# Layer-0 norm, sample-window arithmetic and PE/DMA issue-order edges in the two-layer decoder kernel

A Trainium2 kernel in Tile, reviewed for correctness before it was run.

## The reference

~~~python
import math
import jax, jax.numpy as jnp
from jax import lax
import numpy as np
D_MODEL = 1024
BATCH = 1
SEQ = 1024
DEPTH = 2
DEC_BATCH = 8
DEC_SEQ = 4
PAST_LEN = 2048
PAGE_SIZE = 128
N_A_LAYERS = DEPTH // 2
N_B_LAYERS = DEPTH - N_A_LAYERS
POOL_WINDOWS = (2, 4, 8, 16)
N_POOL_GROUPS = len(POOL_WINDOWS)
POOL_CH = D_MODEL // N_POOL_GROUPS
POOL_BUF = max(POOL_WINDOWS) - 1
HEAD_DIM = 64
ATTN_WINDOWS = (128, 512, 2048)
ATTN_DILATIONS = (1, 4, 16)
N_ATTN_GROUPS = len(ATTN_WINDOWS)
KV_PER_GROUP = 2
Q_PER_KV = 3
HEADS_PER_GROUP = KV_PER_GROUP * Q_PER_KV
N_Q_HEADS = N_ATTN_GROUPS * HEADS_PER_GROUP
N_KV_HEADS = N_ATTN_GROUPS * KV_PER_GROUP
Q_WIDTH = N_Q_HEADS * HEAD_DIM
KV_WIDTH = N_KV_HEADS * HEAD_DIM
KV_WINDOW = max(ATTN_WINDOWS)
Q_BLOCK = 128
ROPE_THETA = 10000.0
D_FF = 4 * D_MODEL
EPS = 1e-6
kernel_name = "yoco_pool_dilated_swa_decoder_step"
def _rmsnorm(x, g):
    xf = x.astype(jnp.float32)
    y = xf * lax.rsqrt(jnp.mean(xf * xf, axis=-1, keepdims=True) + EPS) * g.astype(jnp.float32)
    return y.astype(x.dtype)
def _rope(x, pos):
    inv = ROPE_THETA ** (-jnp.arange(0, HEAD_DIM, 2, dtype=jnp.float32) / HEAD_DIM)
    ang = pos.astype(jnp.float32)[:, None] * inv[None, :]
    cos = jnp.cos(ang)[None, :, None, :]
    sin = jnp.sin(ang)[None, :, None, :]
    xf = x.astype(jnp.float32)
    x1, x2 = xf[..., : HEAD_DIM // 2], xf[..., HEAD_DIM // 2:]
    return jnp.concatenate([x1 * cos - x2 * sin, x2 * cos + x1 * sin], axis=-1).astype(x.dtype)
def _pool_mix(u, buf, start_pos, w_pool, pool_scale):
    B, T, D = u.shape
    P = buf.shape[1]
    ue = jnp.concatenate([buf, u], axis=1).astype(jnp.float32)
    cs = jnp.concatenate([jnp.zeros((B, 1, D), jnp.float32), jnp.cumsum(ue, axis=1)], axis=1)
    cs = cs.reshape(B, P + T + 1, N_POOL_GROUPS, POOL_CH)
    hi = P + 1 + jnp.arange(T)
    pos = start_pos + jnp.arange(T)
    means = []
    for g, w in enumerate(POOL_WINDOWS):
        lo = jnp.maximum(hi - w, 0)
        cnt = jnp.minimum(w, pos + 1).astype(jnp.float32)
        means.append((cs[:, hi, g] - cs[:, lo, g]) / cnt[None, :, None])
    mean = jnp.stack(means, axis=2)
    pooled = (mean - u.reshape(B, T, N_POOL_GROUPS, POOL_CH).astype(jnp.float32)).astype(u.dtype)
    y = jnp.einsum('btgc,gce->btge', pooled, w_pool).reshape(B, T, D)
    return y * pool_scale
def _dilated_group_attn(q, k, v, key_offset, window, dilation):
    B, Tq = q.shape[0], q.shape[1]
    qb = math.gcd(Tq, Q_BLOCK)
    nb = Tq // qb
    steps = jnp.arange(window // dilation + 1) * dilation
    scale = HEAD_DIM ** -0.5
    def block(args):
        qi, start = args
        kpos = start + key_offset + jnp.arange(qb)[:, None] - steps[None, :]
        valid = kpos >= 0
        kpos = jnp.maximum(kpos, 0)
        kg = k[:, kpos]
        vg = v[:, kpos]
        s = jnp.einsum('bqgrd,bqkgd->bqgrk', qi, kg, preferred_element_type=jnp.float32) * scale
        s = jnp.where(valid[None, :, None, None, :], s, -jnp.inf)
        lse = jax.nn.logsumexp(s, axis=-1)
        p = jnp.exp(s - lse[..., None]).astype(vg.dtype)
        o = jnp.einsum('bqgrk,bqkgd->bqgrd', p, vg)
        return o, lse
    qs = jnp.swapaxes(q.reshape((B, nb, qb) + q.shape[2:]), 0, 1)
    starts = jnp.arange(nb) * qb
    o, lse = lax.map(block, (qs, starts))
    o = jnp.swapaxes(o, 0, 1).reshape(q.shape)
    lse = jnp.swapaxes(lse, 0, 1).reshape(q.shape[:-1])
    return o, lse
def _dilated_mixer(u, pos, k_all, v_all, key_offset, w_q, w_o):
    B, T, _ = u.shape
    q = _rope((u @ w_q).reshape(B, T, N_Q_HEADS, HEAD_DIM), pos)
    q = q.reshape(B, T, N_ATTN_GROUPS, KV_PER_GROUP, Q_PER_KV, HEAD_DIM)
    outs, lses = [], []
    for g in range(N_ATTN_GROUPS):
        kg = k_all[:, :, g * KV_PER_GROUP:(g + 1) * KV_PER_GROUP]
        vg = v_all[:, :, g * KV_PER_GROUP:(g + 1) * KV_PER_GROUP]
        o, l = _dilated_group_attn(q[:, :, g], kg, vg, key_offset, ATTN_WINDOWS[g], ATTN_DILATIONS[g])
        outs.append(o.reshape(B, T, HEADS_PER_GROUP, HEAD_DIM))
        lses.append(l.reshape(B, T, HEADS_PER_GROUP))
    alpha = jax.nn.softmax(jnp.stack(lses, axis=2), axis=2)
    o = jnp.stack(outs, axis=2) * alpha[..., None].astype(u.dtype)
    return o.reshape(B, T, Q_WIDTH) @ w_o
def _trunk(x, start_pos, pool_bufs, cache_k, cache_v, norm_gains, kv_norm_gain, w_pool, pool_scale,
           w_q, w_o, w_kv, w_up, w_down):
    B, T, _ = x.shape
    pos = start_pos + jnp.arange(T)
    new_pool = []
    k_new = v_new = k_all = v_all = None
    for layer in range(DEPTH):
        g = norm_gains[layer]
        u = _rmsnorm(x, g[0])
        if layer < N_A_LAYERS:
            buf = pool_bufs[layer]
            mix = _pool_mix(u, buf, start_pos, w_pool[layer], pool_scale[layer])
            new_pool.append(jnp.concatenate([buf, u], axis=1)[:, -POOL_BUF:])
        else:
            if layer == N_A_LAYERS:
                kv = _rmsnorm(x, kv_norm_gain) @ w_kv
                k_new = _rope(kv[..., :KV_WIDTH].reshape(B, T, N_KV_HEADS, HEAD_DIM), pos)
                v_new = kv[..., KV_WIDTH:].reshape(B, T, N_KV_HEADS, HEAD_DIM)
                k_all = jnp.concatenate([cache_k, k_new], axis=1)
                v_all = jnp.concatenate([cache_v, v_new], axis=1)
            b = layer - N_A_LAYERS
            mix = _dilated_mixer(u, pos, k_all, v_all, cache_k.shape[1], w_q[b], w_o[b])
        x = x + _rmsnorm(mix, g[1])
        h = _rmsnorm(x, g[2])
        ff = jnp.square(jax.nn.relu(h @ w_up[layer])) @ w_down[layer]
        x = x + _rmsnorm(ff, g[3])
    return x, jnp.stack(new_pool, axis=0), k_new, v_new
def setup_inputs(seed: int = 0) -> dict:
    key = jax.random.key(seed)
    ks = jax.random.split(key, 14)
    f32 = jnp.float32
    kv_buf = min(KV_WINDOW, PAST_LEN)
    nrm = lambda k, s: jax.random.normal(k, s, f32)
    return {
        "x_prompt": nrm(ks[0], (BATCH, SEQ, D_MODEL)),
        "x_sample": nrm(ks[1], (DEC_BATCH, DEC_SEQ, D_MODEL)),
        "cache_pool": nrm(ks[2], (N_A_LAYERS, DEC_BATCH, POOL_BUF, D_MODEL)),
        "cache_k": nrm(ks[3], (DEC_BATCH, kv_buf, N_KV_HEADS, HEAD_DIM)),
        "cache_v": nrm(ks[4], (DEC_BATCH, kv_buf, N_KV_HEADS, HEAD_DIM)),
        "norm_gains": 1.0 + 0.05 * nrm(ks[5], (DEPTH, 4, D_MODEL)),
        "kv_norm_gain": 1.0 + 0.05 * nrm(ks[6], (D_MODEL,)),
        "w_pool": nrm(ks[7], (N_A_LAYERS, N_POOL_GROUPS, POOL_CH, POOL_CH)) * POOL_CH ** -0.5,
        "pool_scale": 1.0 + 0.1 * nrm(ks[8], (N_A_LAYERS, D_MODEL)),
        "w_q": nrm(ks[9], (N_B_LAYERS, D_MODEL, Q_WIDTH)) * D_MODEL ** -0.5,
        "w_o": nrm(ks[10], (N_B_LAYERS, Q_WIDTH, D_MODEL)) * Q_WIDTH ** -0.5,
        "w_kv": nrm(ks[11], (D_MODEL, 2 * KV_WIDTH)) * D_MODEL ** -0.5,
        "w_up": nrm(ks[12], (DEPTH, D_MODEL, D_FF)) * D_MODEL ** -0.5,
        "w_down": nrm(ks[13], (DEPTH, D_FF, D_MODEL)) * D_FF ** -0.5,
    }
def reference(x_prompt, x_sample, cache_pool, cache_k, cache_v, norm_gains, kv_norm_gain, w_pool,
              pool_scale, w_q, w_o, w_kv, w_up, w_down):
    bp = x_prompt.shape[0]
    dt = x_prompt.dtype
    empty_pool = jnp.zeros((N_A_LAYERS, bp, 0, D_MODEL), dt)
    empty_kv = jnp.zeros((bp, 0, N_KV_HEADS, HEAD_DIM), dt)
    y_prompt, pool_prompt, k_p, v_p = _trunk(
        x_prompt, 0, empty_pool, empty_kv, empty_kv, norm_gains, kv_norm_gain, w_pool, pool_scale,
        w_q, w_o, w_kv, w_up, w_down)
    y_sample, pool_sample, k_s, v_s = _trunk(
        x_sample, PAST_LEN, cache_pool, cache_k, cache_v, norm_gains, kv_norm_gain, w_pool, pool_scale,
        w_q, w_o, w_kv, w_up, w_down)
    k_prompt = k_p[:, -KV_WINDOW:]
    v_prompt = v_p[:, -KV_WINDOW:]
    return (y_prompt, y_sample, pool_prompt, k_prompt, v_prompt, pool_sample, k_s, v_s)
_drawn_inputs = setup_inputs
def setup_inputs(seed=0):
    import zlib
    import numpy as np
    out = dict(_drawn_inputs(seed))
    spreads = {}
    factors = {}
    for name, (base, spread) in spreads.items():
        noise = np.random.default_rng([zlib.crc32(name.encode()), seed]).standard_normal(out[name].shape)
        drawn = base * np.exp(spread * noise) if base else spread * noise
        out[name] = __import__('jax').numpy.asarray(drawn.astype(out[name].dtype))
    for name, factor in factors.items():
        out[name] = (out[name] * factor).astype(out[name].dtype)
    return out
~~~

## The kernel before

This version passed the check below.

Parts that the change does not touch are left out, as marked.

~~~python
from contextlib import ExitStack
import numpy as np
import concourse.bass as bass
import concourse.tile as tile
from concourse import mybir
F32 = mybir.dt.float32
F32R = mybir.dt.float32r
AF = mybir.ActivationFunctionType
OP = mybir.AluOpType
AX = mybir.AxisListType
PSUM = bass.MemoryType.PSUM
NA, NB, TT = 544, 512, 1056
HN = (NA, NB)
PC = ((0, 0, 272), (0, 272, 272), (1, 0, 512))
END, END_POOL = ((0, 256), (256, 256)), (0, 3, 5)
EPS = 1e-6
NEG = -1e30
SCL = 0.125
POOLW = (2, 4, 8, 16)
FG = (1, 4, 16)
C_CORR, C_DM, C_DMN, C_SMP, C_SMN, C_M1, C_M2, C_SM0, C_SEL, C_ID, C_BM, C_END = (
    0, 128, 136, 138, 142, 270, 526, 782, 910, 1294, 1422, 1806)
def wf(ap):
    return ap.bitcast(F32)
class Kern:
    def __init__(self, ctx, tc, h):
        self.ctx, self.tc, self.nc, self.h = ctx, tc, tc.nc, h
        nc = self.nc
        self.xp = ctx.enter_context(tc.tile_pool(name="xp", bufs=1))
        self.cp = ctx.enter_context(tc.tile_pool(name="cp", bufs=1))
        self.rawp = ctx.enter_context(tc.tile_pool(name="rawp", bufs=2))
        self.wp = ctx.enter_context(tc.tile_pool(name="wp", bufs=3))
        self.wq, self.wn, self.wlo, self.ahead, self.wmod = None, 0, 0, 300, 4
        self.rp = ctx.enter_context(tc.tile_pool(name="rp", bufs=3))
        self.paux = ctx.enter_context(tc.tile_pool(name="paux", bufs=1, space=PSUM))
        self.pmm = ctx.enter_context(tc.tile_pool(name="pmm", bufs=2, space=PSUM))
        self.naux, self.ring, self.turn = self.aux, [self.pmm], 0
        self.op = ctx.enter_context(tc.tile_pool(name="op", bufs=1))
        self.xres = [[tc.dram_tile([128, 8, n], F32, name=f"xres{j}{i}") for i, n in enumerate(HN)] for j in range(3)]
        nc.scalar.preload_act_table_set("natural_log_exp_and_others")
    def pool(self, st, name, **k):
        return st.enter_context(self.tc.tile_pool(name=name, reuse_waits="tile", **k))
    def mm(self, i=1):
        self.turn += 1
        return self.ring[self.turn % len(self.ring)].tile([128, 512], F32, name="mm")
    def aux(self):
        return self.paux.tile([128, 512], F32, name="aux")
    def t(self, dt=F32):
        return self.tp.tile([128, NA], dt, name="t", bufs=3)
    def acc(self):
        return self.tp.tile([128, NA], F32, name="acc", bufs=self.nacc)
    def rt(self):
        return self.rp.tile([128, NA], F32, name="r")
    def first(self):
        return self.tc.high_priority()
    def mm3(self, ps, w, c, a, b, first, last):
        nc = self.nc
        c = slice(c * 128, c * 128 + 128)
        nc.tensor.matmul(out=ps, lhsT=w[0][:, c], rhs=a, start=first, stop=False)
        nc.tensor.matmul(out=ps, lhsT=w[0][:, c], rhs=b, start=False, stop=False)
        self.last = nc.tensor.matmul(out=ps, lhsT=w[1][:, c], rhs=a, start=False, stop=last)
    def split(self, hi, lo, src, eng=None):
        nc = self.nc
        nc.scalar.activation(out=hi, in_=src, func=AF.Copy)
        (eng or nc.vector).tensor_tensor(out=lo, in0=src, in1=wf(hi), op=OP.subtract)
    def behind(self, ins):
        self.tc.add_manual_dep(ins.ins, self.last.ins.name, mybir.DependencyInfo(
            mybir.DependencyClass.NoSync, mybir.DependencyReason.DATA), reason="behind")
    def load_w(self, src, gain=None, dst=None, save=None):
        nc = self.nc
        self.wn += 1
        pool = self.wq if self.wq is not None and self.wn % self.wmod == 0 else self.wp
        with self.tc.high_priority(offset=self.ahead):
            r = self.rawp.tile([128, 1024], F32, name="raw")
            nc.sync.dma_start(out=r, in_=src)
            wh, wl = dst or [pool.tile([128, 1024], F32R, name=f"w{z}") for z in "hl"]
            for (c0, c1), g in gain or []:
                v = r.rearrange("p (k c) -> p k c", k=8)[:, :, c0:c1]
                nc.gpsimd.tensor_tensor(
                    out=v, in0=v, in1=self.gn[:, g * 8:g * 8 + 8].unsqueeze(2).to_broadcast([128, 8, c1 - c0]), op=OP.mult)
            if save is not None:
                nc.gpsimd.dma_start(out=save, in_=r)
            self.split(wh, wl, r, eng=nc.gpsimd if self.wlo and self.wn % self.wlo == 0 else None)
        return wh, wl
    def gcol(self, j, k):
        return self.gn[:, j * 8 + k:j * 8 + k + 1]
    def consts(self):
        nc, h = self.nc, self.h
        self.gn = self.cp.tile([128, 96], F32, name="gn")
        nc.scalar.dma_start(out=self.gn, in_=h["gains"])
        o = self.cp.tile([128, 128], F32, name="ones32")
        nc.vector.memset(o, 1.0)
        self.ones32 = o
        self.ones = self.cp.tile([128, 128], F32R, name="ones")
        nc.vector.tensor_copy(out=self.ones, in_=o)
        self.eps = self.cp.tile([128, 1], F32, name="eps")
        nc.vector.memset(self.eps, EPS)
        self.psg = self.cp.tile([128, 8], F32, name="psg")
        nc.vector.tensor_tensor(out=self.psg, in0=self.gn[:, 72:80], in1=self.gn[:, 8:16], op=OP.mult)
    def rstd(self, out, acc, i, rs2=None, rs4=None, pcs=None):
        with self.first():
            self.rstd_(out, acc, i, rs2, rs4, pcs)
    def rstd_(self, out, acc, i, rs2, rs4, pcs=None):
        nc = self.nc
        pcs, late = pcs or self.pieces(i), pcs is not None
        n = sum(w for _, w in pcs)
        if not isinstance(acc, list):
            hi, lo = self.t(F32R), self.t(F32R)
            self.split(hi[:, :n], lo[:, :n], acc)
        d = self.t()[:, :n]
        for j, (o, w) in enumerate(pcs):
            if isinstance(acc, list):
                ps = acc[j]
            else:
                ps = self.naux()[:, :w]
                nc.tensor.matmul(out=ps, lhsT=self.ones, rhs=hi[:, o:o + w], start=True, stop=False)
                nc.tensor.matmul(out=ps, lhsT=self.ones, rhs=lo[:, o:o + w], start=False, stop=True)
            if rs4 is None:
                nc.vector.tensor_scalar(d[:, o:o + w], ps, 1.0 / 1024, EPS, op0=OP.mult, op1=OP.add)
            else:
                nc.vector.scalar_tensor_tensor(out=d[:, o:o + w], in0=ps, scalar=1.0 / 1024, in1=rs4[:, o:o + w],
                                               op0=OP.mult, op1=OP.mult)
        r, t = self.t()[:, :n], self.t()[:, :n]
        if rs4 is not None and not late:
            nc.vector.tensor_scalar(d, d, EPS, None, op0=OP.add)
        nc.scalar.activation(out=r, in_=d, func=AF.Ln, bias=self.eps if late else 0.0)
        if late:
            nc.vector.tensor_scalar(out[:, :n], d, EPS, None, op0=OP.add)
            d = out[:, :n]
        nc.scalar.activation(out=r, in_=r, func=AF.Exp, scale=-0.5)
        nc.scalar.activation(out=t, in_=r, func=AF.Square)
        if rs2 is not None:
            nc.vector.tensor_tensor(out=r, in0=r, in1=rs2, op=OP.mult)
        nc.vector.scalar_tensor_tensor(out=t, in0=t, scalar=-0.5, in1=d, op0=OP.mult, op1=OP.mult)
        nc.vector.scalar_tensor_tensor(out=out[:, :n], in0=t, scalar=1.5, in1=r, op0=OP.add, op1=OP.mult)
    def sumsq(self, acc, src, n, k, scale=1.0, eng=None):
        nc = self.nc
        if k == 0:
            nc.scalar.activation(out=acc, in_=src, func=AF.Square, scale=scale)
        else:
            s = self.t()[:, :n]
            nc.scalar.activation(out=s, in_=src, func=AF.Square, scale=scale)
            (eng or nc.gpsimd).tensor_tensor(out=acc, in0=acc, in1=s, op=OP.add)
    def pesum(self, src, i, pool):
        nc = self.nc
        ps = self.sums(i, pool)
        for k in range(8):
            s = self.t()[:, :HN[i]]
            nc.scalar.activation(out=s, in_=src(k), func=AF.Square)
            self.pe_add(ps, s, i, k == 0, k == 7)
        return ps
    def sums(self, i, pool):
        return [pool.tile([128, 512], F32, name="sum")[:, :w] for _, w in self.pieces(i)]
    def pe_add(self, ps, s, i, first, last):
        for j, (o, w) in enumerate(self.pieces(i)):
            self.nc.tensor.matmul(out=ps[j], lhsT=self.ones32, rhs=s[:, o:o + w], start=first, stop=last)
    def pieces(self, i):
        return ((0, 272), (272, 272)) if i == 0 else ((0, 512),)
    def layer0(self, sl, st):
        nc, h, tc = self.nc, self.h, self.tc
        X = self.X = [None, None]
        XL = self.XL = [None, None]
        pa = self.pool(sl, "l0a", bufs=1)
        pb = self.pool(st, "l0b", bufs=1, side="right")
        pq = self.pool(st, "l0q", bufs=2, space=PSUM, side="right")
        self.tp, self.nacc = self.pool(st, "l0t", bufs=3, side="right"), 1
        mix = [pa.tile([128, 8, NA], F32, name="mixa"), None]
        x0 = [pa.tile([128, 8, NA], F32, name="x0a"), None]
        x0[1] = pb.tile([128, 8, NB], F32, name="x0b")
        def load_x(i):
            for k in range(0, 8, 2):
                nc.sync.dma_start(out=x0[i][:, k:k + 2, :], in_=h[f"x{i}"][:, k:k + 2, :])
        load_x(0)
        self.consts()
        cc = pb.tile([128, 128], F32, name="cc")
        nc.scalar.dma_start(out=cc, in_=h["cst"][:, :128])
        smp = self.xp.tile([128, 4256], F32, name="xl0")
        ext, *se = (smp[:, o:o + 152 * k].rearrange("p (k b t) -> p k b t", k=k, b=8)
                    for o, k in ((0, 8), (1216, 8), (2432, 6), (3344, 4), (3952, 2)))
        new = ext[:, :, :, 15:19]
        nc.sync.dma_start(out=smp[:, :1216], in_=h["cpool"].rearrange("p k b t -> p (k b t)"))
        wu = [pb.tile([128, 1024], F32, name=f"wu{u}") for u in range(2)]
        for u in range(2):
            nc.sync.dma_start(out=wu[u], in_=h["wpool"][u])
        load_x(1)
        U = [self.xp.tile([128, 8, 528], F32, name=f"xh{i}") for i in (0, 1)]
        mix[1] = self.xp.tile([128, 8, NB], F32, name="xl1")
        nc.gpsimd.memset(U[0][:, :, 0:16], 0.0)
        rsu, ms = [None, None], [None, None]
        def norm(i):
            rsu[i] = self.cp.tile([128, NA], F32, name=f"rs{i}")[:, :HN[i]]
            if i:
                for k in range(8):
                    self.sumsq(rsu[1], x0[1][:, k, :], NB, k, eng=nc.vector)
            self.rstd(rsu[i], rsu[i] if i else self.pesum(lambda k: x0[i][:, k, :], i, pq), i)
        def mixer(i):
            n = HN[i]
            rs = rsu[i]
            def unorm(g):
                for k in (2 * g, 2 * g + 1):
                    nc.vector.scalar_tensor_tensor(out=U[i][:, k, 16:528], in0=x0[i][:, k, :512],
                                                   scalar=self.gcol(0, k), in1=rs[:, :512], op0=OP.mult, op1=OP.mult)
            def window(g):
                w = POOLW[g]
                eng = nc.vector
                ks = slice(2 * g, 2 * g + 2)
                cur, d, lo = U[i][:, ks, :], 1, 0
                while d < w:
                    s = pb.tile([128, 2, 528], F32, name="s" if g < 3 else "s3", bufs=2)
                    lo += d
                    eng.tensor_tensor(out=s[:, :, lo:528], in0=cur[:, :, lo:528], in1=cur[:, :, lo - d:528 - d], op=OP.add)
                    cur, d = s, 2 * d
                if i == 0:
                    cv = cc[:, g * 32:g * 32 + 32].rearrange("p (k t) -> p k t", k=2)
                    eng.tensor_tensor(out=cur[:, :, 16:32], in0=cur[:, :, 16:32], in1=cv, op=OP.mult)
                return cur
            def samples():
                b8 = lambda a: a.rearrange("p (b t) -> p b t", b=8)
                for k in range(8):
                    nc.vector.scalar_tensor_tensor(out=new[:, k], in0=b8(x0[0][:, k, 512:]), scalar=self.gcol(0, k),
                                                   in1=b8(rs[:, 512:NA]), op0=OP.mult, op1=OP.mult)
                cur, d, lo, pd = ext, 1, 0, []
                for g in range(4):
                    s = se[g]
                    lo += d
                    nc.vector.tensor_tensor(out=s[:, :, :, lo:19], in0=cur[:, :, :, lo:19], in1=cur[:, :, :, lo - d:19 - d], op=OP.add)
                    cur, d = s[:, 2:], 2 * d
                    pd.append(s[:, 0:2])
                return pd
            def sdiff(g, e, pd):
                for k in range(2):
                    nc.vector.scalar_tensor_tensor(
                        out=pd[:, k, 512:].rearrange("p (b t) -> p b t", b=8), in0=e[:, k, :, 15:19], scalar=1.0 / POOLW[g],
                        in1=new[:, 2 * g + k], op0=OP.mult, op1=OP.subtract)
            def product(g, cur):
                w = POOLW[g]
                pd = pb.tile([128, 2, NA], F32, name="pd", bufs=2)
                nc.vector.scalar_tensor_tensor(out=pd[:, :, :512], in0=cur[:, :, 16:528], scalar=1.0 / w,
                                               in1=U[i][:, 2 * g:2 * g + 2, 16:528], op0=OP.mult, op1=OP.subtract)
                if i == 0:
                    sdiff(g, sd[g], pd)
                for mo in range(2):
                    m = 2 * g + mo
                    if ms[i] is None:
                        ms[i] = self.acc()[:, :n] if i else self.sums(i, pq)
                    sq = ms[i] if i and m == 0 else self.t()[:, :n]
                    for o, wd in self.pieces(i):
                        ps = self.mm(i)[:, :wd]
                        for ki in range(2):
                            c = ((g % 2) * 4 + ki * 2 + mo) * 128
                            ins = nc.tensor.matmul(out=ps, lhsT=wu[g // 2][:, c:c + 128], rhs=pd[:, ki, o:o + wd],
                                                   start=ki == 0, stop=ki == 1)
                            if i and ki == 0:
                                self.behind(ins)
                        nc.scalar.activation(out=sq[:, o:o + wd], in_=ps, func=AF.Square, scale=self.gcol(9, m))
                        nc.scalar.activation(out=mix[i][:, m, o:o + wd], in_=ps, func=AF.Copy, scale=self.psg[:, m:m + 1])
                    if i == 0:
                        self.pe_add(ms[i], sq, i, m == 0, m == 7)
                    elif m:
                        nc.vector.tensor_tensor(out=ms[i], in0=ms[i], in1=sq, op=OP.add)
            sd = None
            for g in range(4):
                unorm(g)
                c = window(g)
                if i == 0 and g == 0:
                    sd = samples()
                yield -7.0
                product(g, c)
                yield 1.0
            if i == 0:
                for k in range(8):
                    nc.sync.dma_start(out=h["pool_s"][:, k], in_=ext[:, k, :, 4:19])
            else:
                nc.sync.dma_start(out=h["pool_p"], in_=U[1][:, :, 513:528])
        def update(i):
            n = HN[i]
            F = ms[i] if i else self.acc()
            self.rstd(F, ms[i], i)
            X[i] = self.xp.tile([128, 8, HN[i]], F32R, name=f"xh{i}")
            XL[i] = self.xp.tile([128, 8, HN[i]], F32R, name=f"xl{i}")
            for m in range(8):
                t = mix[i][:, m, :]
                nc.vector.tensor_tensor(out=t, in0=t, in1=F[:, :n], op=OP.mult)
                nc.vector.tensor_tensor(out=x0[i][:, m, :], in0=x0[i][:, m, :], in1=t, op=OP.add)
                self.hi_lo(i, m, x0[i][:, m, :], 2)
                if m % 2:
                    nc.sync.dma_start(out=self.xres[0][i][:, m - 1:m + 1, :], in_=x0[i][:, m - 1:m + 1, :])
        def sums(i):
            self.rs[i] = self.cp.tile([128, NA], F32, name=f"rs{i}")[:, :HN[i]]
            for m in range(8):
                self.sumsq(self.rs[i], x0[i][:, m, :], HN[i], m, eng=nc.vector)
        def second():
            norm(1)
# ... lines 294 to 310 left out
    def mlp(self, l, i, pools, le=0):
# ... lines 312 to 316 left out
        def up(w, hh, pc):
            _, o, n = pc
            X, XL = self.X[i], self.XL[i]
# ... lines 320 to 341 left out
        def chunk(c, last=False):
            for f in range(4):
                w = self.load_w(wm[c, f])
                st["H"][c, f] = [hp.tile([128, n], F32R, name=f"h{j}{i}") for j in range(2)]
# ... lines 346 to 350 left out
            if c == 0:
                st["y"] = yp.tile([128, 8, n], F32, name=f"y{i}")
            if c == 7:
                xs = st["xs"] = []
                for m in range(8):
                    xs.append(hp.tile([128, n], F32, name=f"h{m % 2}{i}"))
# ... lines 357 to 366 left out
        def body(c0, c1):
            for c in range(c0, c1):
                yield from chunk(c)
                if c == 1:
                    if l == 0:
                        self.rstd_(self.rs[i], self.rs[i], i, None, None)
                    rs2 = st["rs2"] = pools[2].tile([128, n], F32, name=f"rs2{i}")
# ... lines 374 to 386 left out
        def end():
            yield from chunk(7, True)
            xs, ha = [], hp
            for m in range(8):
                xs.append(pools[4].tile([128, n], F32, name=f"xs{m}"))
# ... lines 392 to 394 left out
    def finish(self, y, xs, acc, rs2, wm, down):
        nc, h = self.nc, self.h
        wd = [self.xp.tile([128, 8, NA], F32R, name=f"x{z}0").rearrange("p a b -> p (a b)") for z in "hl"]
        w = [self.load_w(wm[4 + u], dst=[t[:, u * 1024:u * 1024 + 1024] for t in wd]) for u in range(4)]
        F = self.acc()
# ... lines 400 to 425 left out
    def residual(self, i, y, F, g, x, where, whole=None):
        nc, h = self.nc, self.h
        X, XL = self.X[i], self.XL[i]
# ... lines 429 to 441 left out
    def xnorm(self, i, y):
        n = HN[i]
        rs = self.rs[i] = self.cp.tile([128, NA], F32, name=f"rs{i}")[:, :n]
# ... lines 445 to 447 left out
    def attention(self):
        nc, h, tc = self.nc, self.h, self.tc
        s1 = self.s1 = ExitStack()
        self.idn = self.cp.tile([128, 128], F32, name="ones32")
# ... lines 452 to 455 left out
        cst = self.ap.tile([128, 512], F32, name="acst")
        nc.gpsimd.dma_start(out=cst[:, :512], in_=h["cst"][:, C_M1:C_M1 + 512])
        self.mask = (cst[:, 0:256], cst[:, 256:512])
        self.og = self.pb.tile([128, 3, 256], F32, name="og")
        self.pS = self.pool(s1, "pS", bufs=1, space=PSUM)
        pme = self.pool(s1, "pme", bufs=1, space=PSUM)
        self.ring = [pme, self.pmm, self.pmm]
    def scratch(self):
        tc = self.tc
# ... lines 465 to 472 left out
    def projections(self, i, pa):
        nc, h = self.nc, self.h
        X, XL, n = self.X[i], self.XL[i], HN[i]
        c0 = (0, NA)[i]
        C, S = (pa.tile([128, n], F32, name=nm) for nm in ("cos", "sin"))
        for T, nm in ((C, "cos"), (S, "sin")):
            nc.sync.dma_start(out=T, in_=h[nm][:, c0:c0 + n])
            with self.first():
                nc.vector.tensor_tensor(out=T, in0=T, in1=self.rs[i], op=OP.mult)
        pcs = [pc for pc in PC if pc[0] == i]
        def load(u, gain):
            return self.load_w(self.pw[u]) if i else self.load_w(h["wqkv"][u], gain, save=self.pw[u])
        def proj_v(g):
            F = FG[g]
            w = load(g * 5 + 4, [((0, 128), 8)])
            vs = self.rt()
            v = lambda a: a.rearrange("p (i f) -> p f i", f=F)
            for _, o, n in pcs:
                ps = self.mm()[:, :n]
                for k in range(8):
                    self.mm3(ps, w, k, X[:, k, o:o + n], XL[:, k, o:o + n], k == 0, k == 7)
                m = min(n, 512 - o)
                ov = vs[:, :512].rearrange("p (f i) -> p f i", f=F)[:, :, o // F:(o + m) // F]
                with self.first():
                    nc.vector.tensor_tensor(out=ov, in0=v(ps[:, :m]), in1=v(self.rs[i][:, o:o + m]), op=OP.mult)
                    if m < n:
                        nc.vector.tensor_tensor(out=vs[:, 512:], in0=ps[:, m:], in1=self.rs[i][:, 512:], op=OP.mult)
                yield cost(24, n)
            nc.gpsimd.dma_start(out=h["vo"][g][:, c0:c0 + HN[i]], in_=vs[:, :HN[i]])
            yield -3.0
            V = [self.pb.tile([128, 768], F32R, name=f"PT{z}")[:, :512].rearrange("p (b k d) -> p b k d", b=4, k=2) for z in "hl"]
            ps = self.mm()
            for b in range(4):
                nc.tensor.transpose(ps[:, b * 128:b * 128 + 128], vs[:, b * 128:b * 128 + 128], self.idn)
            pv = ps.rearrange("p (b k d) -> p b k d", b=4, k=2)
            with self.first():
                self.split(V[0], V[1], pv)
            for z in range(2):
                nc.sync.dma_start(out=self.vd[g, i][:, :, :, z * 64:z * 64 + 64], in_=wf(V[z]))
            if i == 0:
                ps = self.mm()
                nc.tensor.transpose(ps[:32, :128], vs[:, 512:NA], self.idn)
                self.VN[g] = self.p2.tile([32, 128], F32, name=f"VN{g}")
                nc.scalar.activation(out=self.VN[g], in_=ps[:32, :128], func=AF.Copy)
            yield 0.6
        def proj(g, kv):
            F = FG[g]
            if kv == 0 and i == 0:
                self.QF[g] = self.p2.tile([128, 2, 4, 2, 3, 4], F32, name=f"QF{g}")
                nc.gpsimd.memset(self.QF[g], 0.0)
                self.KN[g] = self.p2.tile([128, 32], F32, name=f"KN{g}")
            gain = [((0, 96), 4), ((96, 128), 8)]
            wa, wb = (load(g * 5 + kv * 2 + z, gain) for z in range(2))
            ar = pa.tile([128, NA], F32, name="ar")
            br = pa.tile([128, NA], F32, name="br")
            for _, o, n in pcs:
# ... lines 529 to 535 left out
                t1, t2 = self.rt()[:, :n], self.rt()[:, :n]
                perm = lambda a: a.rearrange("p (i f) -> p f i", f=F)
                inner = lambda a: a[:, :512].rearrange("p (f i) -> p f i", f=F)[:, :, o // F:(o + m) // F]
                with self.first():
                    for x, t, ps in ((ar, t1, pss[0]), (br, t2, pss[1])):
                        nc.vector.tensor_tensor(out=t, in0=ps, in1=S[:, o:o + n], op=OP.mult)
                        nc.vector.tensor_tensor(out=inner(x), in0=perm(ps[:, :m]), in1=perm(C[:, o:o + m]), op=OP.mult)
                        if m < n:
                            nc.vector.tensor_tensor(out=x[:, 512:], in0=ps[:, m:], in1=C[:, 512:], op=OP.mult)
                    for x, t, op in ((ar, t2, OP.subtract), (br, t1, OP.add)):
                        nc.vector.tensor_tensor(out=inner(x), in0=inner(x), in1=perm(t[:, :m]), op=op)
                        if m < n:
                            nc.vector.tensor_tensor(out=x[:, 512:], in0=x[:, 512:], in1=t[:, m:], op=op)
                yield cost(48, n)
            n = HN[i]
            for z, r in ((0, ar), (32, br)):
                nc.scalar.dma_start(out=h["ko"][g * 2 + kv, z:z + 32, c0:c0 + n], in_=r[96:128, :n])
            for z, r in ((0, ar), (1, br)):
                hi = self.pb.tile([128, 768], F32R, name="P", bufs=2)[:, :512]
                lo = self.pb.tile([128, 768], F32R, name="PT" + "hl"[z])[:, :512]
                nc.scalar.activation(out=hi, in_=r[:, :512], func=AF.Copy)
                nc.vector.tensor_tensor(out=lo, in0=r[:, :512], in1=wf(hi), op=OP.subtract)
                for y, src in ((0, hi), (1, lo)):
# ... lines 559 to 578 left out
    def att_loads(self, i):
        nc = self.nc
        n = HN[i]
        bh, bl = (self.xp.tile([128, 8 * n], F32R, name=f"x{z}{i}") for z in "hl")
        if i == 0:
            Q, K = (bh[:, :1536], bh[:, 1536:3072]), (bh[:, 3072:4096], bl[:, :1024])
            V = (bl[:, 1024:2048], bl[:, 2048:3072])
        else:
            Q, K = (bl[:, :1536], bl[:, 1536:3072]), (bh[:, :2048], bh[:, 2048:4096])
            V = (bl[:, 3072:4096], self.pb.tile([128, 1024], F32R, name="Vx"))
# ... lines 589 to 609 left out
    def att_tasks(self, i, load):
        sets = {0: load(0), 1: load(1)}
        tasks = []
        for j in range(6):
            g, kv = j // 2, j % 2
            for b in range(4):
                tasks.append(self.block(g, kv, b, i, sets, load if b == 2 and 1 < j + 1 < 6 else None))
            if kv and i == 0:
                tasks += [self.sample(g, bg) for bg in range(2)]
            if kv and g:
                tasks.append(self.stats(g, i))
        return tasks
    def pipeline(self, tasks, gap):
        for s in range(len(tasks) + 2):
            for z in (2, 1, 0):
                if 0 <= s - z < len(tasks) and tasks[s - z][z]:
                    tasks[s - z][z]()
            yield 2.0
            yield -gap
    def block(self, g, kv, b, i, sets, load):
        nc, pb = self.nc, self.pb
        j = g * 2 + kv
        prev = i == 1 or (g == 0 and b > 0)
        z = 0 if prev else 128
        k0 = 0 if prev else 1
        S_ = {}
        def scores():
            if load:
                sets[j + 1] = load(j + 1)
            if kv == 0 and b == 0:
                if g == 0:
                    self.A[i] = self.ap.tile([128, 3, 4, 2, 6], F32, name=f"A{i}")
                    self.ST[g, i] = self.A[i][:, 0]
                else:
                    self.ST[g, i] = self.ap.tile([128, 4, 2, 6], F32, name=f"ST{g}{i}")
            st = self.ST[g, i]
            QS, K, V = sets[j]
            if g == 0:
                c1 = (4 * i + b + 1) * 128
                c0 = c1 - (256 if prev else 128)
                vs = [V[:, i, b]]
                if prev:
                    vs.insert(0, V[:, i, b - 1] if b else V[:, 0, 3])
            else:
                c0 = b * (256 if i else 128)
                c1 = c0 + (256 if prev else 128)
                vs = [V[:, 0, b]] + ([V[:, 1, b]] if i else [])
            S_["vs"] = vs
            mask = self.mask[1 if g == 2 else 0]
            S = self.pS.tile([128, 2, 2, 256], F32, name="S")
            P = S_["P"] = pb.tile([128, 3, 256], F32, name="P", bufs=2)
            for r in range(3):
                q = QS[:, r, b * 128:b * 128 + 128]
                o = S[:, r // 2, r % 2, z:]
                nc.tensor.matmul(out=o, lhsT=q, rhs=K[:, 0, c0:c1], start=True, stop=False)
                nc.tensor.matmul(out=o, lhsT=q, rhs=K[:, 1, c0:c1], start=False, stop=True)
            for r in range(3):
                nc.vector.tensor_tensor_reduce(out=P[:, r, z:], in0=S[:, r // 2, r % 2, z:], in1=mask[:, z:], scale=1.0,
                                               scalar=-3.0e38, op0=OP.add, op1=OP.max,
                                               accum_out=st[:, b, 0, kv * 3 + r:kv * 3 + r + 1])
            nm = pb.tile([128, 3], F32, name="nm", bufs=3)
            nc.vector.tensor_scalar(nm, st[:, b, 0, kv * 3:kv * 3 + 3], -SCL, None, op0=OP.mult)
            for r in range(3):
                nc.scalar.activation(out=P[:, r, z:], in_=P[:, r, z:], func=AF.Exp, bias=nm[:, r:r + 1], scale=SCL,
                                     accum_out=st[:, b, 1, kv * 3 + r:kv * 3 + r + 1])
        def turn():
            P = S_["P"]
            PT = self.pS.tile([128, 2, 512], F32, name="PT")
            for kb in range(k0, 2):
                for r in range(3):
                    nc.tensor.transpose(PT[:, kb, r * 128:r * 128 + 128], P[:, r, kb * 128:kb * 128 + 128], self.idn)
            hi = S_["hi"] = pb.tile([128, 2, 384], F32R, name="PTh")
            lo = S_["lo"] = pb.tile([128, 2, 384], F32R, name="PTl")
            self.split(hi[:, k0:], lo[:, k0:], PT[:, k0:, :384])
        def values():
            hi, lo, vs = S_["hi"], S_["lo"], S_["vs"]
            ps = self.aux()
            for kb in range(k0, 2):
                v = vs[kb - k0]
                nc.tensor.matmul(out=ps[:, :384], lhsT=v, rhs=hi[:, kb, :], start=kb == k0, stop=False)
                nc.tensor.matmul(out=ps[:, :384], lhsT=v, rhs=lo[:, kb, :], start=False, stop=kb == 1)
            p = kv * 64
            og = self.og[p:p + 64, :, b % 2 * 128:b % 2 * 128 + 128]
            po = lambda h: ps[h:h + 64, :384].rearrange("p (r t) -> p r t", r=3)
            nc.scalar.activation(out=og, in_=po(64), func=AF.Copy)
            nc.vector.tensor_tensor(out=og, in0=po(0), in1=og, op=OP.add)
            if b % 2:
                nc.scalar.dma_start(out=self.oscr[g * 3:g * 3 + 3, i, p:p + 64, b * 128 - 128:b * 128 + 128]
                                  .rearrange("r p t -> p r t"), in_=self.og[p:p + 64])
        return scores, turn, values
    def stats(self, g, i):
        nc, F = self.nc, FG[g]
        S_ = {}
        def out():
            ps = self.pS.tile([128, 2, 512], F32, name="PT")
            for b in range(4):
                nc.tensor.transpose(ps[:12, 0, b * 128:b * 128 + 128], self.ST[g, i][:, b].rearrange("p k h -> p (k h)"), self.idn)
            r = S_["r"] = self.pb.tile([128, 768], F32, name="P", bufs=2)[:12, :512]
            nc.scalar.activation(out=r.rearrange("p (i f) -> p f i", f=F),
                                 in_=ps[:12, 0].rearrange("p (f i) -> p f i", f=F), func=AF.Copy)
        def back():
            ps = self.aux()
            for b in range(4):
                nc.tensor.transpose(ps[:, b * 12:b * 12 + 12], S_["r"][:, b * 128:b * 128 + 128], self.idn[:12, :12])
            nc.scalar.activation(out=self.A[i][:, g].rearrange("p b k h -> p (b k h)"), in_=ps[:, :48], func=AF.Copy)
        return None, out, back
    def sample_consts(self):
        nc, h, pb, cp = self.nc, self.h, self.p2, self.ap
        c2 = pb.tile([128, 270], F32, name="c2")
# ... lines 719 to 722 left out
        self.ms = cp.tile([128, 2, 3], F32, name="ms")
        self.ls = cp.tile([128, 2, 3], F32, name="ls")
        self.QZ = pb.tile([128, 4, 96], F32, name="QZ")
        nc.gpsimd.memset(self.QZ, 0.0)
        self.OS = {}
    def sample(self, g, bg):
# ... lines 729 to 733 left out
        S_ = {}
        def scores():
# ... lines 736 to 738 left out
            S = self.pS.tile([128, 2, 2, 256], F32, name="S").rearrange("p a b c -> p a (b c)")
            for b in range(4):
                kt = p2.tile([128, 512], F32, name="kv", bufs=4)
# ... lines 742 to 744 left out
            P = S_["P"] = pb.tile([128, 768], F32, name="P", bufs=2)[:96]
            mx = p2.tile([128, 2], F32, name="mx", bufs=2)[:96]
# ... lines 747 to 758 left out
            nm = p2.tile([128, 1], F32, name="nms", bufs=2)[:96]
# ... lines 760 to 762 left out
        def turn():
            P = S_["P"]
            PT = self.pS.tile([128, 2, 512], F32, name="PT")
# ... lines 766 to 768 left out
            pt = S_["pt"] = pb.tile([128, 2, 384], F32, name="PTh")
            nc.scalar.activation(out=pt[:, 0, :nph * 96], in_=PT[:, 0, :nph * 96], func=AF.Copy)
            nc.scalar.activation(out=pt[:32, 1, :96], in_=PT[:32, 1, :96], func=AF.Copy)
        def values():
            pt = S_["pt"]
            po = self.aux()
            for f in range(nph):
                vt = p2.tile([128, 512], F32, name="kv", bufs=4)
                nc.sync.dma_start(out=vt, in_=h["vc0"][bg] if g == 0 else h["vc1"][g - 1, bg, f])
                nc.tensor.matmul(out=po[:96], lhsT=pt[:, 0, f * 96:f * 96 + 96], rhs=vt, start=f == 0, stop=f == nph - 1)
            ex = p2.tile([128, 640], F32, name="ex")[:96].rearrange("p (c d) -> p c d", c=10)
            nc.vector.tensor_tensor(out=ex[:, 0:8], in0=po[:96].rearrange("p (c d) -> p c d", c=8),
                                    in1=DM.unsqueeze(2).to_broadcast([96, 8, 64]), op=OP.mult)
            pn = self.pS.tile([128, 2, 512], F32, name="PT")[:, 0]
# ... lines 783 to 785 left out
            os = OS[g, bg] = p2.tile([128, 64], F32, name=f"os{g}{bg}")
            nc.vector.tensor_reduce(out=os[:96], in_=ex.rearrange("p c d -> p d c"), axis=AX.X, op=OP.add)
        return scores, turn, values
    def sample_ends(self):
        nc, p2 = self.nc, self.p2
        self.ONS = self.ap.tile([128, 9, 32], F32, name="ons")
        for bg in range(2):
            M = p2.tile([128, 4], F32, name="M", bufs=2)[:96]
# ... lines 794 to 816 left out
    def joint(self, i, pc):
        nc, h = self.nc, self.h
        self.sel = pc.tile([128, 384], F32R, name="sel")
        s32 = pc.tile([128, 384], F32, name="s32")
        nc.gpsimd.dma_start(out=s32, in_=h["cst"][:, C_SEL:C_SEL + 384])
        nc.gpsimd.tensor_copy(out=self.sel, in_=s32)
        self.Z = pc.tile([128, 4, 3, 32], F32, name="Z")
        nc.gpsimd.memset(self.Z, 0.0)
        n = HN[i]
        hx, lx = (self.xp.tile([128, 8, n], F32R, name=f"x{z}{i}") for z in "hl")
        self.ONH[i, 8] = [self.op.tile([128, NA], F32R, name=f"o{z}")[:, :n] for z in "hl"]
# ... lines 828 to 830 left out
        def jn():
            turn[0] ^= 1
            t = self.pS.tile([128, 2, 512], F32, name="PT") if turn[0] else \
                self.pS.tile([128, 2, 2, 256], F32, name="S").rearrange("p a b c -> p a (b c)")
            return t[:, 0, :], t[:, 1, :]
        A = self.A[i]
        m, l = A[:, :, :, 0], A[:, :, :, 1]
        M = pc.tile([128, 4, 6], F32, name="jM")
        E = pc.tile([128, 3, 4, 6], F32, name="jE")
        V = pc.tile([128, 3, 4, 6], F32, name="jV")
# ... lines 841 to 853 left out
        ps = self.pS.tile([128, 2, 512], F32, name="PT")
        for b in range(4):
            nc.tensor.transpose(ps[:96, 0, b * 128:b * 128 + 128], self.Z[:, b].rearrange("p g c -> p (g c)"), self.idn)
        al = pc.tile([128, 512], F32R, name="al")[:96]
# ... lines 858 to 860 left out
        for g in range(3):
            F = FG[g]
            pss = []
            for r in range(3):
# ... lines 865 to 867 left out
                O = self.rt()
# ... lines 869 to 882 left out
    def wo(self, i, yp):
# ... lines 884 to 886 left out
        yt = yp.tile([128, 8, n], F32, name=f"y{i}")
# ... lines 888 to 913 left out
        self.X[i] = self.xp.tile([128, 8, n], F32R, name=f"xh{i}")
        self.XL[i] = self.xp.tile([128, 8, n], F32R, name=f"xl{i}")
# ... lines 916 to 941 left out
    def run(self):
# ... lines 943 to 1007 left out
        body, tail = there[1]
        def last():
            yield from body(7, 8)
            yield from tail()
# ... lines 1012 to 1027 left out
def consts_np():
    c = np.zeros((128, C_END), np.float32)
    for g, w in enumerate(POOLW):
        t = np.arange(16)
        c[:, g * 32:g * 32 + 32] = np.tile(w / np.minimum(w, t + 1), 2)[None]
# ... lines 1033 to 1059 left out
def rope_np():
    inv = (10000.0 ** (-np.arange(0, 64, 2) / 64)).astype(np.float32)
    pos = np.concatenate([np.arange(512), np.tile(2048 + np.arange(4), 8), np.arange(512, 1024)]).astype(np.float32)
    ang = (inv[:, None] * pos[None, :]).astype(np.float32).astype(np.float64)
    f = lambda a: np.tile(a.astype(np.float32), (4, 1))
# ... lines 1065 to 1109 left out
OUTS = {"y0": (128, 8, NA), "y1": (128, 8, NB), "pool_p": (128, 8, 15), "pool_s": (128, 8, 8, 15),
# ... lines 1111 to 1138 left out
def kernel(**inputs):
# ... lines 1140 to 1143 left out
    h = {n: nc.dram_tensor("in_" + n, a.shape, F32, kind="ExternalInput").ap() for n, a in arrays.items()}
    for n, s in OUTS.items():
        h[n] = nc.dram_tensor("out_" + n, s, F32, kind="ExternalOutput").ap()
# ... lines 1147 to 1151 left out
~~~

## The change

The change tightens the schedule without changing the mathematics. The first half's norm now sums squares on ScalarE and VectorE and reduces them with the split `ones` matmuls, as the second half already did. The sample window's per-channel loops become a few wide vector instructions, and part of the pool-mix evacuation moves from ScalarE to VectorE. NoSync edges keep attention, transpose and norm matmuls behind the latest dense `mm3` traced, and keep the first two weight loads behind the first activation loads.

~~~diff
--- before.py
+++ after.py
@@ -33,9 +33,9 @@
         self.wq, self.wn, self.wlo, self.ahead, self.wmod = None, 0, 0, 300, 4
         self.rp = ctx.enter_context(tc.tile_pool(name="rp", bufs=3))
         self.paux = ctx.enter_context(tc.tile_pool(name="paux", bufs=1, space=PSUM))
         self.pmm = ctx.enter_context(tc.tile_pool(name="pmm", bufs=2, space=PSUM))
-        self.naux, self.ring, self.turn = self.aux, [self.pmm], 0
+        self.naux, self.ring, self.turn, self.last = self.aux, [self.pmm], 0, None
         self.op = ctx.enter_context(tc.tile_pool(name="op", bufs=1))
         self.xres = [[tc.dram_tile([128, 8, n], F32, name=f"xres{j}{i}") for i, n in enumerate(HN)] for j in range(3)]
         nc.scalar.preload_act_table_set("natural_log_exp_and_others")
     def pool(self, st, name, **k):
@@ -63,17 +63,21 @@
         nc = self.nc
         nc.scalar.activation(out=hi, in_=src, func=AF.Copy)
         (eng or nc.vector).tensor_tensor(out=lo, in0=src, in1=wf(hi), op=OP.subtract)
     def behind(self, ins):
-        self.tc.add_manual_dep(ins.ins, self.last.ins.name, mybir.DependencyInfo(
-            mybir.DependencyClass.NoSync, mybir.DependencyReason.DATA), reason="behind")
+        if self.last is not None:
+            self.tc.add_manual_dep(ins.ins, self.last.ins.name, mybir.DependencyInfo(
+                mybir.DependencyClass.NoSync, mybir.DependencyReason.DATA), reason="behind")
     def load_w(self, src, gain=None, dst=None, save=None):
         nc = self.nc
         self.wn += 1
         pool = self.wq if self.wq is not None and self.wn % self.wmod == 0 else self.wp
         with self.tc.high_priority(offset=self.ahead):
             r = self.rawp.tile([128, 1024], F32, name="raw")
-            nc.sync.dma_start(out=r, in_=src)
+            ins = nc.sync.dma_start(out=r, in_=src)
+            if self.wn <= 2:
+                self.tc.add_manual_dep(ins.ins, self.xin0.ins.name, mybir.DependencyInfo(
+                    mybir.DependencyClass.NoSync, mybir.DependencyReason.DATA), reason="behind the activations")
             wh, wl = dst or [pool.tile([128, 1024], F32R, name=f"w{z}") for z in "hl"]
             for (c0, c1), g in gain or []:
                 v = r.rearrange("p (k c) -> p k c", k=8)[:, :, c0:c1]
                 nc.gpsimd.tensor_tensor(
@@ -112,9 +116,9 @@
             if isinstance(acc, list):
                 ps = acc[j]
             else:
                 ps = self.naux()[:, :w]
-                nc.tensor.matmul(out=ps, lhsT=self.ones, rhs=hi[:, o:o + w], start=True, stop=False)
+                self.behind(nc.tensor.matmul(out=ps, lhsT=self.ones, rhs=hi[:, o:o + w], start=True, stop=False))
                 nc.tensor.matmul(out=ps, lhsT=self.ones, rhs=lo[:, o:o + w], start=False, stop=True)
             if rs4 is None:
                 nc.vector.tensor_scalar(d[:, o:o + w], ps, 1.0 / 1024, EPS, op0=OP.mult, op1=OP.add)
             else:
@@ -168,10 +172,11 @@
         x0 = [pa.tile([128, 8, NA], F32, name="x0a"), None]
         x0[1] = pb.tile([128, 8, NB], F32, name="x0b")
         def load_x(i):
             for k in range(0, 8, 2):
-                nc.sync.dma_start(out=x0[i][:, k:k + 2, :], in_=h[f"x{i}"][:, k:k + 2, :])
+                self.xin = nc.sync.dma_start(out=x0[i][:, k:k + 2, :], in_=h[f"x{i}"][:, k:k + 2, :])
         load_x(0)
+        self.xin0 = self.xin
         self.consts()
         cc = pb.tile([128, 128], F32, name="cc")
         nc.scalar.dma_start(out=cc, in_=h["cst"][:, :128])
         smp = self.xp.tile([128, 4256], F32, name="xl0")
@@ -188,12 +193,11 @@
         nc.gpsimd.memset(U[0][:, :, 0:16], 0.0)
         rsu, ms = [None, None], [None, None]
         def norm(i):
             rsu[i] = self.cp.tile([128, NA], F32, name=f"rs{i}")[:, :HN[i]]
-            if i:
-                for k in range(8):
-                    self.sumsq(rsu[1], x0[1][:, k, :], NB, k, eng=nc.vector)
-            self.rstd(rsu[i], rsu[i] if i else self.pesum(lambda k: x0[i][:, k, :], i, pq), i)
+            for k in range(8):
+                self.sumsq(rsu[i], x0[i][:, k, :], HN[i], k, eng=nc.vector)
+            self.rstd(rsu[i], rsu[i], i)
         def mixer(i):
             n = HN[i]
             rs = rsu[i]
             def unorm(g):
@@ -215,11 +219,12 @@
                     eng.tensor_tensor(out=cur[:, :, 16:32], in0=cur[:, :, 16:32], in1=cv, op=OP.mult)
                 return cur
             def samples():
                 b8 = lambda a: a.rearrange("p (b t) -> p b t", b=8)
-                for k in range(8):
-                    nc.vector.scalar_tensor_tensor(out=new[:, k], in0=b8(x0[0][:, k, 512:]), scalar=self.gcol(0, k),
-                                                   in1=b8(rs[:, 512:NA]), op0=OP.mult, op1=OP.mult)
+                raw = x0[0][:, :, 512:].rearrange("p k (b t) -> p k b t", b=8)
+                nc.vector.tensor_tensor(out=new, in0=raw, in1=b8(rs[:, 512:NA]).unsqueeze(1).to_broadcast([128, 8, 8, 4]), op=OP.mult)
+                nc.vector.tensor_tensor(out=new, in0=new, in1=self.gn[:, 0:8].unsqueeze(2).unsqueeze(3).to_broadcast([128, 8, 8, 4]),
+                                        op=OP.mult)
                 cur, d, lo, pd = ext, 1, 0, []
                 for g in range(4):
                     s = se[g]
                     lo += d
@@ -227,12 +232,11 @@
                     cur, d = s[:, 2:], 2 * d
                     pd.append(s[:, 0:2])
                 return pd
             def sdiff(g, e, pd):
-                for k in range(2):
-                    nc.vector.scalar_tensor_tensor(
-                        out=pd[:, k, 512:].rearrange("p (b t) -> p b t", b=8), in0=e[:, k, :, 15:19], scalar=1.0 / POOLW[g],
-                        in1=new[:, 2 * g + k], op0=OP.mult, op1=OP.subtract)
+                nc.vector.scalar_tensor_tensor(
+                    out=pd[:, :, 512:].rearrange("p k (b t) -> p k b t", b=8), in0=e[:, :, :, 15:19], scalar=1.0 / POOLW[g],
+                    in1=new[:, 2 * g:2 * g + 2], op0=OP.mult, op1=OP.subtract)
             def product(g, cur):
                 w = POOLW[g]
                 pd = pb.tile([128, 2, NA], F32, name="pd", bufs=2)
                 nc.vector.scalar_tensor_tensor(out=pd[:, :, :512], in0=cur[:, :, 16:528], scalar=1.0 / w,
@@ -252,9 +256,12 @@
                                                    start=ki == 0, stop=ki == 1)
                             if i and ki == 0:
                                 self.behind(ins)
                         nc.scalar.activation(out=sq[:, o:o + wd], in_=ps, func=AF.Square, scale=self.gcol(9, m))
-                        nc.scalar.activation(out=mix[i][:, m, o:o + wd], in_=ps, func=AF.Copy, scale=self.psg[:, m:m + 1])
+                        if i == 0 and g == 3:
+                            nc.vector.tensor_scalar(mix[i][:, m, o:o + wd], ps, self.psg[:, m:m + 1], None, op0=OP.mult)
+                        else:
+                            nc.scalar.activation(out=mix[i][:, m, o:o + wd], in_=ps, func=AF.Copy, scale=self.psg[:, m:m + 1])
                     if i == 0:
                         self.pe_add(ms[i], sq, i, m == 0, m == 7)
                     elif m:
                         nc.vector.tensor_tensor(out=ms[i], in0=ms[i], in1=sq, op=OP.add)
@@ -502,9 +509,9 @@
             yield -3.0
             V = [self.pb.tile([128, 768], F32R, name=f"PT{z}")[:, :512].rearrange("p (b k d) -> p b k d", b=4, k=2) for z in "hl"]
             ps = self.mm()
             for b in range(4):
-                nc.tensor.transpose(ps[:, b * 128:b * 128 + 128], vs[:, b * 128:b * 128 + 128], self.idn)
+                self.behind(nc.tensor.transpose(ps[:, b * 128:b * 128 + 128], vs[:, b * 128:b * 128 + 128], self.idn))
             pv = ps.rearrange("p (b k d) -> p b k d", b=4, k=2)
             with self.first():
                 self.split(V[0], V[1], pv)
             for z in range(2):
@@ -660,9 +667,9 @@
             P = S_["P"] = pb.tile([128, 3, 256], F32, name="P", bufs=2)
             for r in range(3):
                 q = QS[:, r, b * 128:b * 128 + 128]
                 o = S[:, r // 2, r % 2, z:]
-                nc.tensor.matmul(out=o, lhsT=q, rhs=K[:, 0, c0:c1], start=True, stop=False)
+                self.behind(nc.tensor.matmul(out=o, lhsT=q, rhs=K[:, 0, c0:c1], start=True, stop=False))
                 nc.tensor.matmul(out=o, lhsT=q, rhs=K[:, 1, c0:c1], start=False, stop=True)
             for r in range(3):
                 nc.vector.tensor_tensor_reduce(out=P[:, r, z:], in0=S[:, r // 2, r % 2, z:], in1=mask[:, z:], scale=1.0,
                                                scalar=-3.0e38, op0=OP.add, op1=OP.max,
@@ -676,18 +683,18 @@
             P = S_["P"]
             PT = self.pS.tile([128, 2, 512], F32, name="PT")
             for kb in range(k0, 2):
                 for r in range(3):
-                    nc.tensor.transpose(PT[:, kb, r * 128:r * 128 + 128], P[:, r, kb * 128:kb * 128 + 128], self.idn)
+                    self.behind(nc.tensor.transpose(PT[:, kb, r * 128:r * 128 + 128], P[:, r, kb * 128:kb * 128 + 128], self.idn))
             hi = S_["hi"] = pb.tile([128, 2, 384], F32R, name="PTh")
             lo = S_["lo"] = pb.tile([128, 2, 384], F32R, name="PTl")
             self.split(hi[:, k0:], lo[:, k0:], PT[:, k0:, :384])
         def values():
             hi, lo, vs = S_["hi"], S_["lo"], S_["vs"]
             ps = self.aux()
             for kb in range(k0, 2):
                 v = vs[kb - k0]
-                nc.tensor.matmul(out=ps[:, :384], lhsT=v, rhs=hi[:, kb, :], start=kb == k0, stop=False)
+                self.behind(nc.tensor.matmul(out=ps[:, :384], lhsT=v, rhs=hi[:, kb, :], start=kb == k0, stop=False))
                 nc.tensor.matmul(out=ps[:, :384], lhsT=v, rhs=lo[:, kb, :], start=False, stop=kb == 1)
             p = kv * 64
             og = self.og[p:p + 64, :, b % 2 * 128:b % 2 * 128 + 128]
             po = lambda h: ps[h:h + 64, :384].rearrange("p (r t) -> p r t", r=3)
~~~

## The check

The check is the build for the chip, then a run in the instruction-level simulator with its race detector on. The run must end, and the outputs must be finite and agree with the reference within bounds. The ways it can end:

A. it passes
B. a data race: two accesses to the same memory (SBUF, PSUM or DRAM) that nothing orders, a PSUM bank conflict among them
C. a semaphore race: a wait that different increments can meet, or an increment or clear that is not ordered with a wait and can change what the wait sees
D. deadlock or hang: instructions wait on each other for ever, whether the build finds the cycle, the simulator stops, or the run times out
E. NaN or inf turns up in an output or on the way
F. wrong values: finite, but they differ from the reference by more than the check allows
G. a read of memory that was never written or still holds another tile's data, or an access out of bounds
H. the build refuses the kernel: no space, an operand or instruction that the hardware rules do not allow, or a check of the builder such as low-precision accumulation
I. the chip stops the program with an error

## The review, before the run

**1. Wide `scalar_tensor_tensor` in `sdiff` (least trusted).** The old code looped over `k` with two free dimensions. The new operands are [128, 2, 8, 4].
- The Trainium skill's page on DVE scalar operands says the three-3-D-pattern tensor_tensor layout has no immediate. An instruction carrying `1.0 / POOLW[g]` may therefore accept fewer dimensions.
- Strides: `pd[:, :, 512:]` is (544, 4, 1), and its last two dimensions merge to 2x32.
- `e[:, :, :, 15:19]` and `new[:, 2 * g:2 * g + 2]` are (152, 19, 1). Since 152 = 8*19, they merge to 16x4.
- Every operand therefore needs only two free dimensions once merged. A refusal requires a dimension check made before merging. Values and order agree.

**2. `samples()`.** `raw` is [128,8,8,4] at strides 544, 4, 1. The `rs` broadcast has strides 0, 4, 1, and the gain broadcast over `gn[:, 0:8]` has 1, 0, 0. Columns 0..7 are exactly `gcol(0, k)`. The existing window adds already use tensor_tensor on four-dimensional access patterns. The second multiply is exactly in place, and the dependency tracker orders it after the first.

**3. Two readers of one PSUM bank.** For `i == 0 and g == 3`, ScalarE squares `ps` while VectorE runs `tensor_scalar(mix..., ps, ...)`. No data dependency links them. The PSUM page of the Trainium skill counts read against read as a collision. Tile serialises any same-bank pair of two engines within a tensor, so the two reads are ordered. The output is disjoint from `sq`, and `psg[:, m:m + 1]` is a valid [P, 1] scalar.

**4. norm(0).**
- `sumsq` at k = 0 writes all 544 columns of `rsu[0]`, and k = 1..7 add on VectorE.
- `rstd_` takes the non-list path: hi and lo, then pieces 272 + 272, each in its own `aux` tile from one slot. The first is evacuated into `d` before the second is written.
- The `t` tag has three slots for hi, lo, d, r, t. The slots for r and t free up when the matmuls finish reading hi and lo, all earlier in code order.
- `out` aliases `acc`, but `acc` is last read by the split.
- `ms[0]` still takes exactly two `sum` tiles from `pq` with `bufs=2`; fewer tiles now compete for them.
- `ones` and `ones32` are both written in `consts()` first.

**5. `behind` edges.**
- Each edge points from a new PE instruction to an `mm3` matmul already traced, so the explicit edges form no cycle. `self.last` starts as None, which covers norm(0).
- Both ends are on PE, so NoSync is adequate. Real data waits remain.
- Danger arises only if that `mm3` waits for a slot freed by the instruction behind it or by work that waits on that instruction. `PTh` and `PTl` are the candidates: `turn` writes them and `values` reads them one pipeline step later, while `proj` and `proj_v` use the same tags.
- If projections are woven with blocks, a projection's `PTh` write waits for `values`, which now waits for the latest `mm3`. The three `mm` slots (`[pme, pmm, pmm]`, one plus two) let a second-half unit's two accumulators proceed. A cycle needs more than about one unit traced in that gap. The weaving code is not shown, so this stays open.
- `P` has two slots. A projection's `hi` can use the second, but frees it only after its own DMAs and the VectorE subtract that writes `lo`, which itself needs the `PTh` or `PTl` slot.
- In the MLP, `rstd_` at `c == 1` follows the `down` matmuls of that chunk, whose inputs for l = 0 come from unnormalised X, so nothing is circular.

**6. Weight-load edge.** `self.xin0` is set immediately after `load_x(0)`. The first two `load_w` calls should come from the MLP, which needs layer-0 results. Both DMAs issue from `nc.sync` and share no data, so NoSync only orders issue.

**7. Uninitialised reads and numerics.** `lo` reaches 15 at w = 16, so columns 15:19 of every `se[g]` are written. Reassociating x·g·rs costs an ulp. The hi/lo reduction was already in use for i = 1.

Chances: A 64%, B 4%, C 1%, D 10%, E 1%, F 4%, G 2%, H 13%, I 1%.
Forecast: A.

## The result

The version passed the check. It also gave the right result on a Trainium2 chip.

## Which parts matter

Each of these was run through the same check:

- the change without its part at lines 75 to 116 (from `nc.sync.dma_start(out=r, in_=src)`) of the kernel before: passed the check
- the change without its part at lines 664 to 689 (from `nc.tensor.matmul(out=o, lhsT=q, rhs=K[:, 0, c0:c1], start=True, stop=F`) of the kernel before: passed the check

## Why

The version passes, and the evidence is one full run, a right result on a chip, and two runs with a part left out. The other reasons come from reading the code.

**The issue-order edges.** `behind` ties a PE instruction to the latest traced `mm3` matmul. Both ends are on PE and share no data, so the edge only constrains order; data and slot waits are added separately.
- The run without the block edges (`scores`, `turn`, `values`) passed.
- The run without lines 75 to 116 passed. That part holds both the weight-load edge to `self.xin0` and the `self.behind(...)` in `rstd_`.
- Neither part, left out alone, is therefore needed to pass the check, and the full version shows that neither closes a cycle here.
- The edge in `proj_v` was not left out separately.
- The guard `if self.last is not None` matters. `norm(0)` runs `rstd_` before `update(0)` has made `X[0]`, so no `mm3` on it exists yet. Without the initial `None` and the guard, construction would stop on a missing attribute (not run).

**`rstd_` on the first half.** `norm(0)` now takes the non-list path with pieces of 272 and 272.
- In code order: the split writes `hi` and `lo`; piece 0's matmuls fill `aux`; `tensor_scalar` writes `d`; piece 1's matmuls fill `aux` again.
- The `t` tag has three slots, which `hi`, `lo` and `d` fill. Then `r` and `t` reuse the slots of `hi` and `lo` after the last matmuls have read them.
- With two slots there would be a cycle (not run). The write of `d` would wait for `hi` or `lo`, held until piece 1's later matmuls. Those would wait for the single `aux` slot, which frees only after piece 0 is evacuated into `d`.
- The input `acc` is the same tile as `out`, but the split is its last reader and the final write comes later.

**Two readers of one bank.** For `i == 0 and g == 3`, ScalarE squares `ps` and VectorE scales the same `ps`. No data links the two. The Trainium skill's PSUM page says two engines reading one bank and quadrant at once collide. The pair is safe because Tile orders accesses to one bank within a tensor; no line of the kernel does it. Hand-placed semaphores would need an explicit wait.

**Wide sample arithmetic.** In `samples()`, the `rs` broadcast has strides 0, 4, 1 over chunk, batch and time. The gain broadcast has 1, 0, 0, so columns 0 to 7 of `gn` follow the chunk as `gcol(0, k)` did. Chunk and batch both have extent 8. Swapping the broadcast axes, for example `unsqueeze(1)` on the gains, would keep the shape legal and give finite wrong values (not run). The second multiply works exactly in place, after the first.

**Wide `sdiff`.** Indices and order match the old loop over `k`. The build accepted the [128, 2, 8, 4] operands.

**Not settled.** The runs do not say whether those operands were accepted as written or after merging dimensions. They do not isolate the `norm`, `samples`, `sdiff` or evacuation changes. The lines that drive the projections and the attention blocks are left out, so the absence of a slot cycle there is known only from the pass. No timing is shown.

## On a chip

The check counts an unordered PSUM bank conflict as a data race, so its pass supports that the ScalarE and VectorE reads of `ps` are ordered; an overlap of the two on a chip, the Trainium skill's PSUM page says, ends with status 1004 and mostly wrong data. Here the full version also gave the right result on a Trainium2 chip; nothing is shown of the two reduced versions on a chip.

## The review in hindsight

The forecast of a pass was right. The deciding steps were the slot count in `rstd_`, the stride check of the broadcasts, and the observation that "Both ends are on PE, so NoSync is adequate."

The stride check carried more weight than the review said. Chunk and batch both have extent 8, so a shape check could not have caught swapped axes. Working out strides 0, 4, 1 and 1, 0, 0 did close that.

The largest doubt, 13% on a refusal, rested on the dimension count of `scalar_tensor_tensor`. The review named a condition for it, a dimension check made before merging, and nothing in the printed code could settle it. The build accepted the operands.

The 10% on a deadlock was fairly left open, because the weaving code is not printed. The runs now show that the block edges are harmless in this schedule and that the kernel also passes without them.

## What to carry to other kernels

When a change adds order-only edges, check that both ends sit on one engine, that the target is already traced or guarded, and that no slot the target waits for is freed only by the instruction placed behind it or by work that waits on that instruction. When per-index loops become one broadcast instruction, work out the stride of every axis, above all where two axes have equal extent. When a second engine starts to read the same PSUM tile, find what orders the two reads, because the Trainium skill's PSUM page counts even read against read as a collision.
